# A change to a kernel

A Trainium2 kernel in Tile. Each change is traced through the code before it is run; then its result is given, and at the end why.

## The inputs

From the reference program:

~~~python
D_MODEL = 2048
BATCH = 1
SEQ = 512
DEPTH = 2
EPS = 1e-6
POOL_WINDOWS = (2, 4, 8, 16)
POOL_GROUPS = len(POOL_WINDOWS)
POOL_WIDTH = D_MODEL // 2
POOL_GC = POOL_WIDTH // POOL_GROUPS
DSA_HEADS = 16
DSA_HEAD_DIM = 64
DSA_WIDTH = DSA_HEADS * DSA_HEAD_DIM
IDX_HEADS = 16
IDX_DIM = 64
DSA_MAX_TOPK = 256
Q_BLOCK = 128
SWA_Q_HEADS = 32
SWA_KV_HEADS = 4
SWA_HEAD_DIM = 64
SWA_WIDTH = SWA_Q_HEADS * SWA_HEAD_DIM
WINDOW = 128
NUM_BUCKETS = 32
MAX_DISTANCE = 1024
BIAS_HEADS = 32
EVEN_SPLITS = (POOL_WIDTH, POOL_WIDTH,
               DSA_WIDTH, DSA_HEAD_DIM, DSA_HEAD_DIM,
               DSA_WIDTH,
               IDX_HEADS * IDX_DIM, IDX_DIM, IDX_HEADS)
EVEN_IN = sum(EVEN_SPLITS)
EVEN_OUT_IN = POOL_WIDTH + DSA_WIDTH
ODD_SPLITS = (SWA_WIDTH, SWA_KV_HEADS * SWA_HEAD_DIM, SWA_KV_HEADS * SWA_HEAD_DIM, SWA_WIDTH)
ODD_IN = sum(ODD_SPLITS)
kernel_name = "hybrid_pool_dsa_swa_sink_block"
_drawn_inputs = setup_inputs
def setup_inputs(seed: int = 0) -> dict:
    key = jax.random.key(seed)
    ks = jax.random.split(key, 16)
    n_even = (DEPTH + 1) // 2
    n_odd = DEPTH // 2
    nrm = jax.random.normal
    f32 = jnp.float32
    return {
        "x": nrm(ks[0], (BATCH, SEQ, D_MODEL), f32),
        "rel_bias": 0.5 * nrm(ks[1], (NUM_BUCKETS, BIAS_HEADS), f32),
        "even_norm": 1.0 + 0.02 * nrm(ks[2], (n_even, D_MODEL), f32),
        "even_w_in": nrm(ks[3], (n_even, D_MODEL, EVEN_IN), f32) * D_MODEL ** -0.5,
        "even_pool_w": nrm(ks[4], (n_even, POOL_GROUPS, POOL_GC, POOL_GC), f32) * POOL_GC ** -0.5,
        "even_pool_scale": 1.0 + 0.02 * nrm(ks[5], (n_even, POOL_WIDTH), f32),
        "even_q_gain": 1.0 + 0.02 * nrm(ks[6], (n_even, DSA_HEAD_DIM), f32),
        "even_k_gain": 1.0 + 0.02 * nrm(ks[7], (n_even, DSA_HEAD_DIM), f32),
        "even_w_out": nrm(ks[8], (n_even, EVEN_OUT_IN, D_MODEL), f32) * EVEN_OUT_IN ** -0.5,
        "odd_norm": 1.0 + 0.02 * nrm(ks[9], (n_odd, D_MODEL), f32),
        "odd_w_in": nrm(ks[10], (n_odd, D_MODEL, ODD_IN), f32) * D_MODEL ** -0.5,
        "odd_q_gain": 1.0 + 0.02 * nrm(ks[11], (n_odd, SWA_HEAD_DIM), f32),
        "odd_k_gain": 1.0 + 0.02 * nrm(ks[12], (n_odd, SWA_HEAD_DIM), f32),
        "odd_sinks": nrm(ks[13], (n_odd, SWA_Q_HEADS), f32),
        "odd_w_out": nrm(ks[14], (n_odd, SWA_WIDTH, D_MODEL), f32) * SWA_WIDTH ** -0.5,
    }
def setup_inputs(seed=0):
    import zlib
    import numpy as np
    out = dict(_drawn_inputs(seed))
    spreads = {}
    factors = {'even_norm': 4.275,
     'even_pool_scale': 7.772,
     'even_q_gain': 8.0,
     'even_k_gain': 8.0,
     'odd_norm': 8.0,
     'odd_q_gain': 8.0,
     'odd_k_gain': 8.0,
     'odd_sinks': 43.528}
    for name, (base, spread) in spreads.items():
        noise = np.random.default_rng([zlib.crc32(name.encode()), seed]).standard_normal(out[name].shape)
        drawn = base * np.exp(spread * noise) if base else spread * noise
        out[name] = jnp.asarray(drawn.astype(out[name].dtype))
    for name, factor in factors.items():
        out[name] = (out[name] * factor).astype(out[name].dtype)
    return out
~~~

## The kernel

This version passes the check below. Parts that the changes do not touch are left out, as marked.

~~~python
import math
from contextlib import ExitStack
import numpy as np
import concourse.bass as bass
import concourse.tile as tile
from concourse import mybir
from concourse.masks import make_identity
from concourse._compat import with_exitstack
F32 = mybir.dt.float32
F32R = mybir.dt.float32r
BF16 = mybir.dt.bfloat16
AF = mybir.ActivationFunctionType
OP = mybir.AluOpType
AX = mybir.AxisListType
P = 128
T = 512
D = 2048
NK = D // P
NT = T // P
# ... lines 20 to 24 left out
E_IN = 5328
O_IN = 4608
P_IN, P_GATE, DQ, DK, D_GATE, IQ, IK = 0, 1024, 2048, 3072, 3200, 4224, 5248
OQ, OK, OG = 0, 2048, 2560
@with_exitstack
def trunk(ctx, tc, x, rel_bias, even_norm, even_w_in, even_pool_w, even_pool_scale, even_q_gain,
# ... lines 31 to 33 left out
    V, S, G, PE = nc.vector, nc.scalar, nc.gpsimd, nc.tensor
    cst = ctx.enter_context(tc.tile_pool(name="cst", bufs=1))
    sb = ctx.enter_context(tc.tile_pool(name="sb", bufs=2))
    ps = ctx.enter_context(tc.tile_pool(name="ps", bufs=1, space=bass.MemoryType.PSUM))
    dr = ctx.enter_context(tc.tile_pool(name="dr", bufs=1, space=bass.MemoryType.DRAM))
# ... lines 39 to 41 left out
    def s2k():
        return sb.tile([P, 512], F32, tag="s2", name="s2", bufs=4)
    def pt():
        return sb.tile([P, 512], F32R, tag="pt", name="pt", bufs=4)
    def ap(a, off, pat):
        return bass.AP(tensor=a.tensor, offset=a.offset + off, ap=pat)
    def rd(t):
        return t.bitcast(F32)
    x2 = x.rearrange("b t d -> (b t) d")
    o2 = out.rearrange("b t d -> (b t) d")
    w_in0 = even_w_in.rearrange("l k c -> (l k) c")
    w_in1 = odd_w_in.rearrange("l k c -> (l k) c")
    w_out0 = even_w_out.rearrange("l k c -> (l k) c")
    w_out1 = odd_w_out.rearrange("l k c -> (l k) c")
    RAW, HALVES, AHEAD = 3, 6, 4
    loads, raws, parts = [], {}, {}
    done = {"load": 0, "split": 0}
# ... lines 59 to 61 left out
    def load_to(n):
        while done["load"] < min(n, len(loads)):
            i = done["load"]
            raw = sb.tile([P, 1024], F32, tag="wr", name="wr", bufs=RAW)
            for view, src in loads[i]:
                if src is None:
                    G.memset(view(raw), 0.0)
                else:
                    nc.sync.dma_start(out=view(raw), in_=src)
            raws[i] = raw
            done["load"] += 1
    def split_to(n):
        while done["split"] < min(n, 2 * len(loads)):
            i = done["split"]
            load_to(i // 2 + 1)
            raw = raws[i // 2][:, i % 2 * 512:i % 2 * 512 + 512]
# ... lines 78 to 88 stand in the diff
    def plan_rows(w, ncols, c0, k0):
        return plan([(lambda r: r.rearrange("p (k c) -> p k c", k=2),
# ... lines 91 to 96 stand in the diff
        PE.matmul(o, wh, xl, start=False, stop=False)
        PE.matmul(o, wl, xh, start=False, stop=stop)
    queue, deferred = [], []
    count = {"queued": 0, "done": 0}
    def col_job(acts, w, ncols, c0, finish, hook=None):
        us = [plan_cols(w, ncols, c0, k0) for k0 in (0, 8)]
        def run():
            acc = bank("acc")
            for k in range(NK):
# ... lines 106 to 111 stand in the diff
                if hook:
                    hook(k)
                if k == NK - 1:
                    finish(acc)
                yield
        queue.append(run())
        count["queued"] += NK
    def row_job(acts, w, ncols, c0, banks, finish, hook=None):
        us = [plan_rows(w, ncols, c0, k0) for k0 in range(0, NK, 2)]
        def run():
            acc = [bank(t) for t in banks]
            for k in range(NK):
                n = us[k // 2] + k % 2
# ... lines 125 to 130 stand in the diff
                                  start=(k == 0 and n == 0), stop=(k == NK - 1 and n == 2))
                if hook:
                    hook(k)
                if k == NK - 1:
                    finish(acc)
                yield
        queue.append(run())
        count["queued"] += NK
    def tick():
# ... lines 140 to 146 stand in the diff
                queue.pop(0)
                continue
# ... lines 149 to 162 stand in the diff
            xs[i, c] = sb.tile([P, 512], F32, tag="y", name="xs", bufs=16)
    def load_x(c):
        for i in range(NT):
            nc.sync.dma_start(out=xs[i, c], in_=x2[i * P:(i + 1) * P, c * 512:(c + 1) * 512])
    def small_unit(k0):
        v4 = lambda r: r.rearrange("p (k c) -> p k c", k=4)
        return plan([
            (lambda r: v4(r)[:, :, 208:256], None),
            (lambda r: v4(r)[:, :, 0:128], ap(w_in0, k0 * P * E_IN + DK, [[E_IN, P], [P * E_IN, 4], [1, 128]])),
            (lambda r: v4(r)[:, :, 128:208], ap(w_in0, k0 * P * E_IN + IK, [[E_IN, P], [P * E_IN, 4], [1, 80]])),
# ... lines 173 to 175 left out
    iq_us[0, 0] = plan_cols(w_in0, E_IN, IQ, 0)
    small_us[1] = small_unit(4)
    small_us[2] = small_unit(8)
    iq_us[0, 1] = plan_cols(w_in0, E_IN, IQ, 8)
# ... lines 180 to 187 left out
    gain1 = cst.tile([P, NK], F32, name="gain1")
# ... lines 189 to 206 left out
        V.tensor_scalar(out=pscale, in0=pscale, scalar1=2.0, scalar2=None, op0=OP.mult)
# ... lines 208 to 218 left out
    G.iota(cnt, pattern=[[1, 16]], base=1, channel_multiplier=0, allow_small_or_imprecise_dtypes=True)
    for g, w in enumerate(POOL_W):
        V.tensor_scalar(out=cinv[:, g, :], in0=cnt, scalar1=float(w), scalar2=None, op0=OP.min)
    V.reciprocal(out=cinv, in_=cinv)
# ... lines 223 to 225 left out
        G.tensor_tensor(out=r, in0=v, in1=mhalf[:, :n], op=OP.pow)
        G.tensor_tensor(out=u, in0=r, in1=v, op=OP.mult)
        G.tensor_tensor(out=u, in0=u, in1=r, op=OP.mult)
        G.tensor_scalar(out=u, in0=u, scalar1=-0.5, scalar2=1.5, op0=OP.mult, op1=OP.add)
        o = cst.tile([P, n], F32, name=name, tag="rs_o", bufs=4)
        G.tensor_tensor(out=o, in0=r, in1=u, op=OP.mult)
        return o
    def head_scale(ss, rstd, rstd2, shape, extra, name):
        n = shape[0] * shape[1]
        v = cst.tile([P, n], F32, name=name + "v", tag="rs_v", bufs=2)
        v3 = v.rearrange("p (a b) -> p a b", a=shape[0])
        V.tensor_tensor(out=v3, in0=ss, in1=rstd2[:, :, None].to_broadcast([P, shape[0], shape[1]]),
                        op=OP.mult)
        G.tensor_scalar(out=v, in0=v, scalar1=1.0 / 64, scalar2=EPS, op0=OP.mult, op1=OP.add)
        r = rsqrt(v, n, name)
        o = cst.tile([P, n], F32, name=name + "o", tag="hs_o", bufs=4)
        o3 = o.rearrange("p (a b) -> p a b", a=shape[0])
        G.tensor_tensor(out=o3, in0=r.rearrange("p (a b) -> p a b", a=shape[0]),
                        in1=rstd[:, :, None].to_broadcast([P, shape[0], shape[1]]), op=OP.mult)
        if extra != 1.0:
            G.tensor_scalar(out=o, in0=o, scalar1=extra, scalar2=None, op0=OP.mult)
        return o3
    def token_scales(ssq, name):
        v = cst.tile([P, NT], F32, name=name + "v")
        V.tensor_scalar(out=v, in0=ssq, scalar1=1.0 / D, scalar2=EPS, op0=OP.mult, op1=OP.add)
        r = rsqrt(v, NT, name)
        rstd = cst.tile([P, NT], F32, name=name + "rstd")
        rstd2 = cst.tile([P, NT], F32, name=name + "rstd2")
        rh = cst.tile([P, NT], F32, name=name + "rh")
        G.tensor_copy(out=rstd, in_=r)
        G.tensor_tensor(out=rstd2, in0=rstd, in1=rstd, op=OP.mult)
        G.tensor_scalar(out=rh, in0=rstd, scalar1=0.5, scalar2=None, op0=OP.mult)
        R = cst.tile([P, 512], F32, tag="R", name=name + "R", bufs=1)
        def spread(tag):
            b = bank(tag)
            for i in range(NT):
                PE.matmul(b[:, i * P:(i + 1) * P], rh[:, i:i + 1].to_broadcast([P, P]), ident,
# ... lines 263 to 287 stand in the diff
        return y[k]
# ... lines 289 to 295 stand in the diff
            self.pool, self.off, self.units, self.width = pool, off, units, width
            self.fill, self.products, self.vals, self.sink, self.yk = fill, products, vals, sink, yk
            self.L, self.ob, self.pend = [], {}, None
        def start(self):
            for h in range(2):
                l = self.pool.tile([P, self.off[-1]], F32, tag="L", name="L", bufs=4)
                self.L.append(l)
# ... lines 303 to 311 stand in the diff
                    for part in range(2):
                        PE.matmul(s[:, dst:dst + kn], q[:, h, b * P:(b + 1) * P], kt()[:, part, k0:k0 + kn],
                                  start=part == 0, stop=part == 1)
                for b, dst, n, k0, kn, kt in step:
                    lb = l[:, self.off[b]:self.off[b + 1]]
                    V.scalar_tensor_tensor(out=lb, in0=s[:, dst:dst + n], scalar=rq[:, b, h:h + 1],
                                           in1=grow(h, b, lb), op0=OP.mult, op1=OP.add)
                b0, b1 = step[0][0], step[-1][0] + 1
                m = nmx[:, b0:b1]
                if b1 - b0 == 1:
                    V.reduce_max(out=m, in_=l[:, self.off[b0]:self.off[b1]], axis=AX.X, negate=self.sink is None)
                else:
                    V.reduce_max(out=m, in_=l[:, self.off[b0]:self.off[b1]].rearrange("p (b n) -> p b n", b=b1 - b0),
# ... lines 325 to 343 stand in the diff
                grp = us[n0:n0 + 2]
                if grp:
                    tb = bank("T")
                    for n, u in enumerate(grp):
                        for h in range(2):
                            PE.transpose(tb[:, (2 * n + h) * P:(2 * n + h + 1) * P],
# ... lines 350 to 362 stand in the diff
            for n, u in enumerate(grp):
                half = u[0] // 2
                if half not in self.ob:
                    self.ob[half] = bank("O")
                o = self.ob[half][:, u[0] % 2 * 256:u[0] % 2 * 256 + 256]
                for part in range(2):
                    PE.matmul(o, self.vals(u[2]), (hi, lo)[part][:, n * 256:(n + 1) * 256],
                              start=u[3] and part == 0, stop=u[4] and part == 1)
                if u[4] and u[0] % 2 == 1:
# ... lines 372 to 383 stand in the diff
            sq = s2k()
            S.activation(sq, acc, AF.Square)
            def stats():
# ... lines 387 to 395 stand in the diff
        n = len(pairs)
        for j in range(n + 1):
            before(j)
            lg = vl = iter(())
            if j < n:
                q, rq = qs[j]
                def two(j=j, q=q, rq=rq):
                    for h in range(2):
                        yield from pairs[j].logits(h, q, rq, grow)
                lg = two()
            if j:
                vl = pairs[j - 1].values()
# ... lines 408 to 413 stand in the diff
                spent = max(spent, int(at * total))
                next(g, None)
# ... lines 416 to 425 stand in the diff
    vv = l0.tile([P, NT, P], F32R, name="vv")
    MO = (0, 128, 384, 768, 1280)
    mask = l0.tile([P, 1280], BF16, name="mask")
    G.memset(mask[:, 0:128], 0.0)
    G.affine_select(out=mask[:, 0:128], in_=mask[:, 0:128], compare_op=OP.is_ge, fill=NEG, base=0,
                    pattern=[[-1, P]], channel_multiplier=1)
    mix_scope = tc.tile_pool(name="mix", bufs=1)
    mx = mix_scope.__enter__()
    ikT = mx.tile([P, 2, 512], F32R, name="ikT")
    SO = {1: 0, 2: 256, 3: 640}
    score = mx.tile([P, 1152], F32, name="score")
    G.memset(score, 0.0)
    for b in (1, 2, 3):
        d = score[:, SO[b] + b * P:SO[b] + (b + 1) * P]
        G.affine_select(out=d, in_=d, compare_op=OP.is_ge, fill=NEG, base=0, pattern=[[-1, P]],
                        channel_multiplier=1)
    xT = dr.tile([D, T], F32, name="xT")
    x1 = dr.tile([T, D], F32, name="x1")
    acts = {}
    def x_tile(k):
# ... lines 446 to 450 left out
        V.scalar_tensor_tensor(out=a[:, 1, :], in0=b, scalar=gain0[:, k:k + 1], in1=rd(a[:, 0, :]),
                               op0=OP.mult, op1=OP.subtract)
        keep = s2k()
        V.tensor_copy(out=keep, in_=b)
        nc.sync.dma_start(out=xT[k * P:(k + 1) * P, :], in_=keep)
        acts[k] = a
    small_ps = [bank("S"), bank("S"), bank("T"), bank("T")]
    iq_ps = [bank("acc")]
# ... lines 459 to 461 left out
    for k in range(NK):
# ... lines 463 to 470 left out
        a = acts[k]
        mm3(iq_ps[0], iv[0][:, k % 4, :], iv[1][:, k % 4, :], a[:, 0, :], a[:, 1, :], k == 0, k == NK - 1)
        if k + 2 < NK:
            x_tile(k + 2)
        for i in range(NT):
            for n, (xx, ww) in enumerate(((0, sh), (1, sh), (0, sl))):
                PE.matmul(small_ps[i][:, 0:256], a[:, xx, i * P:(i + 1) * P], ww[:, k % 2, :],
                          start=(k == 0 and n == 0), stop=(k == NK - 1 and n == 2))
        if k == 6:
            load_constants()
        if 2 <= k < 10:
            for m in (2 * (k - 2), 2 * (k - 2) + 1):
                sq = s2k()
                S.activation(sq, xs[m % 4, m // 4], AF.Square, accum_out=ssq_p[:, m % 4, m // 4:m // 4 + 1])
        if k == 10:
            ssq = cst.tile([P, NT], F32, name="ssq")
# ... lines 487 to 497 stand in the diff
            G.memset(a[:, 0:16], 0.0)
            V.tensor_tensor(out=a[:, 16:528], in0=acc, in1=R, op=OP.mult)
            prev, w = a, 1
            for n in range(g + 1):
                t = mx.tile([P, 528], F32, tag="pss", name="pss", bufs=2)
                lo = 2 * w - 1
                G.tensor_tensor(out=t[:, lo:528], in0=prev[:, lo:528], in1=prev[:, lo - w:528 - w], op=OP.add)
                prev, w = t, 2 * w
            d = s2k()
            V.scalar_tensor_tensor(out=d[:, 16:512], in0=prev[:, 32:528], scalar=1.0 / w, in1=a[:, 32:528],
                                   op0=OP.mult, op1=OP.subtract)
# ... lines 509 to 532 stand in the diff
                    mm3(b, ph[:, k, m * P:(m + 1) * P], pl[:, k, m * P:(m + 1) * P], *pooled[g, k],
# ... lines 534 to 540 stand in the diff
        pool_in(g, 0)
        pool_in(g, 1)
        if g == 3:
# ... lines 544 to 553 stand in the diff
        ya[k] = split_tile(y[k], "yh")
    base0 = count["queued"]
    for j in range(8):
        if j < 7:
            q_job(acts, w_in0, E_IN, DQ + (j + 1) * P, qg0, qs0, j + 1, scales)
        gate_job(acts, w_in0, E_IN, D_GATE + j * P, j, R, (lambda k: k < 14 and give(k)) if j == 7 else None)
    h1 = {}
    acts1 = {}
    sums = {}
    def out0_job(m):
        xt = []
        def hook(k):
            if k == 4:
                xt.append(s2k())
                nc.sync.dma_start(out=xt[0], in_=xT[m * P:(m + 1) * P, :])
            if m == NK - 1 and k:
                acts1[k - 1] = split_tile(h1[k - 1], "h1s")
        def finish(acc):
# ... lines 572 to 597 stand in the diff
    for i in range(NT):
        S.activation(sq[:, i * 64:(i + 1) * 64], small_ps[i][:, 0:64], AF.Square, accum_out=ssk[:, i:i + 1])
    rk = head_scale(ssk[:, :, None], rstd, rstd2, (NT, 1), 1.0, "rk0")
    iw = cst.tile([P, NT, 16], F32, name="iw")
    rw = cst.tile([P, NT], F32, name="rw")
    G.tensor_scalar(out=rw, in0=rstd, scalar1=1.0 / 32, scalar2=None, op0=OP.mult)
    kdt = sb.tile([P, NT, 256], F32, tag="qS", name="kdt", bufs=3)
    kds = []
    for i in range(NT):
# ... lines 607 to 609 left out
        kds.append(kd)
        V.tensor_scalar(out=kd3[:, 0, :, :], in0=p[:, None, 128:192].to_broadcast([P, 2, 64]),
                        scalar1=rstd[:, i:i + 1], scalar2=None, op0=OP.mult)
        S.activation(vv[:, i, 0:64], p[:, 64:128], AF.Copy, scale=rstd[:, i:i + 1])
        V.scalar_tensor_tensor(out=vv[:, i, 64:128], in0=p[:, 64:128], scalar=rstd[:, i:i + 1],
                               in1=rd(vv[:, i, 0:64]), op0=OP.mult, op1=OP.subtract)
        V.tensor_scalar(out=iw[:, i, :], in0=p[:, 192:208], scalar1=rstd[:, i:i + 1],
                        scalar2=rw[:, i:i + 1], op0=OP.mult, op1=OP.mult)
    for i in range(NT):
        p, kd3 = small_ps[i], kds[i].rearrange("p (a r d) -> p a r d", a=2, r=2)
        V.scalar_tensor_tensor(out=kd3[:, 1, 0, :], in0=p[:, 0:64], scalar=rk[:, i, 0:1], in1=kg0,
                               op0=OP.mult, op1=OP.mult)
        V.tensor_copy(out=kd3[:, 1, 1, :], in_=kd3[:, 1, 0, :])
    def key_pair():
        for n, t in ((0, ikT), (1, kT)):
# ... lines 625 to 627 left out
            S.copy(t[:, 0, :], b)
            V.tensor_tensor(out=t[:, 1, :], in0=b, in1=rd(t[:, 0, :]), op=OP.subtract)
    pump(8)
    spread("O")
    pump(4)
    key_pair()
    def index_scores(j):
        q = iq_st[j]
        for h in range(2):
            for b in (1, 2, 3):
                n = (b + 1) * P
                s = bank("S")
                for part in range(2):
# ... lines 641 to 650 stand in the diff
    def bias_rows(oh, n0, n1, h0, h1_, dst):
        n, heads = n1 - n0, h1_ - h0
        t = s2k()
        nc.sync.dma_start(out=t[0:33, :n], in_=oh[:, n0:n1])
        def rows():
            b = bank("O")
            PE.matmul(b[0:heads, :n], relb[:, h0:h1_], t[0:33, :n], start=True, stop=True)
            r = s2k()
            S.copy(r[0:heads, :n], b[0:heads, :n])
# ... lines 660 to 666 stand in the diff
        return g
    pump(6)
    for j in range(8):
        while len(iq_st) <= j:
# ... lines 671 to 676 stand in the diff
        c = score[:, SO[b]:SO[b] + (b + 1) * P]
        for _ in range(TOPK // 8):
            m8 = cst.tile([P, 8], F32, tag="m8", name="m8", bufs=2)
            V.max(out=m8, in_=c)
            V.match_replace(out=c, in_to_replace=m8, in_values=c, imm_value=TAKEN)
            pump(2)
            n += 1
            if n % 16 == 4:
                bias_rows(*rows.pop(0))
        V.tensor_scalar(out=mask[:, MO[b]:MO[b + 1]], in0=c, scalar1=-2e38, scalar2=NEG,
                        op0=OP.is_gt, op1=OP.mult)
    while len(y) < 7 or 0 not in qs0:
# ... lines 689 to 694 stand in the diff
    G0 = {}
    def fill0(j):
        def fill(L):
            for h in range(2):
                g = G0.pop((j, h))
                for b in range(NT):
                    n = (b + 1) * P
                    G.tensor_tensor(out=L[h][:, MO[b]:MO[b + 1]], in0=g[:, 512 - n:512],
                                    in1=mask[:, MO[b]:MO[b + 1]], op=OP.add)
        return fill
    def load_bias0(j):
        for h in range(2):
            G0[j, h] = bias_tile(at, rv0, 640, 2 * j + h, 512)
    units0 = [(b, MO[b] + c * P, c, c == 0, c == b) for b in range(NT) for c in range(b + 1)]
    prod0 = [[(b, 0, (b + 1) * P, 0, max((b + 1) * P, 256), lambda: kT)] for b in range(NT)]
    pairs = [Pair(at, NT, MO, units0, 0, fill0(j), prod0, lambda c: vv[:, c, :], yk=8 + j) for j in range(8)]
    load_bias0(0)
    pairs[0].start()
    def before0(j):
        if j + 1 < 8:
# ... lines 715 to 734 stand in the diff
        ssk1 = cst.tile([P, NT, 4], F32, name="ssk1")
        for i in range(NT):
            sq = s2k()
            S.activation(sq[:, 0:256], kv[i][:, 0:256], AF.Square)
            V.reduce_sum(out=ssk1[:, i, :], in_=sq[:, 0:256].rearrange("p (g d) -> p g d", g=4), axis=AX.X)
        rk = head_scale(ssk1, rstd, rstd2, (NT, 4), 1.0, "rk1")
        for i in range(NT):
            src = kv[i][:, 256:512].rearrange("p (g d) -> p g d", g=4)
            S.activation(vv1[:, i, :, 0:64], src, AF.Copy, scale=rstd[:, i:i + 1])
            V.scalar_tensor_tensor(out=vv1[:, i, :, 64:128], in0=src, scalar=rstd[:, i:i + 1],
                                   in1=rd(vv1[:, i, :, 0:64]), op0=OP.mult, op1=OP.subtract)
        for g in range(4):
            for i in range(NT):
                V.scalar_tensor_tensor(out=kn[:, i, g, :], in0=kv[i][:, g * 64:(g + 1) * 64],
                                       scalar=rk[:, i, g:g + 1], in1=kg1, op0=OP.mult, op1=OP.mult)
    def key_tile(g):
# ... lines 751 to 753 left out
        t = l1.tile([P, 2, 512], F32R, tag="kT", name="kT1", bufs=1)
        for h in range(2):
            o = slice(h * 64, h * 64 + 64)
# ... lines 757 to 769 stand in the diff
    base1 = count["queued"]
    q_job(acts1, w_in1, O_IN, OQ + 2 * P, qg1, qs1, 2, scales1)
    for j in range(16):
# ... lines 773 to 779 stand in the diff
    ssq1 = cst.tile([P, NT], F32, name="ssq1")
    V.tensor_copy(out=ssq1, in_=b[:, 0:NT])
# ... lines 782 to 788 stand in the diff
        for h in range(2):
            G1[j, h] = bias_tile(l1, rv1, 512, 2 * j + h, 384)
    units1 = [(b, b * 256 + c * P, max(b - 1, 0) + c if b else 0, c == 0, c == 1 or b == 0)
              for b in range(NT) for c in range(1 if b == 0 else 2)]
    def prods1(g):
        return [[(b, b % 2 * 256, 256, max(b - 1, 0) * P, 256, lambda: kts[g]) for b in (b0, b0 + 1)]
                for b0 in (0, 2)]
    cur = {}
    pairs = []
    for j in range(16):
        pairs.append(Pair(l1, NT, (0, 256, 512, 768, 1024), units1, 0, lambda L: None, prods1(j // 4),
                          lambda c, j=j: vv1[:, c, j // 4, :],
                          sink=lambda h, j=j: sinks[:, 2 * j + h:2 * j + h + 1], yk=j))
# ... lines 802 to 805 left out
    def after1(j):
        if j % 4 == 3 and j < 15:
            key_tile(j // 4 + 1)
# ... lines 809 to 817 stand in the diff
    while 0 not in qs1 or 0 not in kts:
        pump(1)
    res = {}
    def out_job(s, banks):
        def finish(acc):
            for i in range(NT):
                r = res[i]
                V.tensor_tensor(out=r, in0=acc[i], in1=r, op=OP.add)
                nc.sync.dma_start(out=o2[i * P:(i + 1) * P, s * 512:(s + 1) * 512], in_=r)
        def hook(k):
            if k in (8, 9, 10, 11):
                i = k - 8
                res[i] = s2k()
                nc.sync.dma_start(out=res[i], in_=x1[i * P:(i + 1) * P, s * 512:(s + 1) * 512])
        row_job(ya, w_out1, D, s * 512, banks, finish, hook)
    out_job(0, ("acc", "acc", "S", "S"))
    attend(pairs, qs1, grow1,
# ... lines 835 to 841 stand in the diff
        "odd_w_out"]
def _onehots():
    starts = list(range(16)) + [16, 21, 27, 35, 46, 59, 77, 99, 128, 166, 216, 280, 363, 470]
    bucket = lambda n: max(i for i, s in enumerate(starts) if s <= n)
# ... lines 846 to 856 left out
def kernel(**inputs):
# ... lines 858 to 863 left out
    for name, v in given:
        arrays[f"in_{name}"] = v
        args.append(nc.dram_tensor(f"in_{name}", v.shape, mybir.dt.from_np(v.dtype), kind="ExternalInput").ap())
    args.append(nc.dram_tensor("out_0", (1, T, D), F32, kind="ExternalOutput").ap())
# ... lines 868 to 871 left out
~~~

## The check

Each version is built for the chip and then run in the instruction-level simulator with its race detector on. The run must end, and the outputs must be finite and agree with the reference within bounds. A version can fail by a data race, a semaphore race, a deadlock, NaN or inf, wrong values, a read of memory that it has not written, or a refusal by the build. The simulator fills memory that was never written with NaN and refuses most reads of bytes that still belong to an earlier tile. Tile gives a tile its slot at its first write; tiles of one tag take their slots in the order in which the code first writes them, while other ready work may be reordered; a deadlock over slots is found when the kernel is built.

## Change 1, to the kernel above

~~~diff
--- before.py
+++ after.py
@@ -78,11 +78,13 @@
             hi = sb.tile([P, 512], F32R, tag="wh", name="wh", bufs=HALVES)
             lo = sb.tile([P, 512], F32R, tag="wl", name="wl", bufs=HALVES)
             S.copy(hi, raw)
-            V.tensor_tensor(out=lo, in0=raw, in1=rd(hi), op=OP.subtract)
+            later(1, lambda i=i, raw=raw, hi=hi, lo=lo: low_part(i, raw, hi, lo), ("w", i))
             parts[i] = (hi, lo)
             done["split"] += 1
-            if i % 2:
-                load_to(i // 2 + 1 + RAW)
+    def low_part(i, raw, hi, lo):
+        V.tensor_tensor(out=lo, in0=raw, in1=rd(hi), op=OP.subtract)
+        if i % 2:
+            load_to(i // 2 + 1 + RAW)
     def plan_cols(w, ncols, c0, k0):
         return plan([(lambda r: r.rearrange("p (k c) -> p k c", k=8),
                       ap(w, k0 * P * ncols + c0, [[ncols, P], [P * ncols, 8], [1, P]]))])
@@ -91,6 +93,7 @@
                       ap(w, k0 * P * ncols + c0, [[ncols, P], [P * ncols, 2], [1, 512]]))])
     def view(n, k):
         split_to(n + 1)
+        flush(("w", n))
         return [t.rearrange("p (k c) -> p k c", k=k) for t in parts[n]]
     def mm3(o, wh, wl, xh, xl, start, stop):
         PE.matmul(o, wh, xh, start=start, stop=False)
@@ -106,6 +109,7 @@
                 u = us[k // 8] + k % 8 // 4
                 hi, lo = view(u, 4)
                 a = acts[k]
+                flush(("split", id(a)))
                 mm3(acc, hi[:, k % 4, :], lo[:, k % 4, :], a[:, 0, :], a[:, 1, :], k == 0, k == NK - 1)
                 if k % 4 == 0:
                     split_to(u + 1 + AHEAD)
@@ -125,6 +129,7 @@
                 u = view(n, 1)
                 split_to(n + 1 + AHEAD)
                 a = acts[k]
+                flush(("split", id(a)))
                 for i in range(NT):
                     for n, (xx, ww) in enumerate(((0, 0), (1, 0), (0, 1))):
                         PE.matmul(acc[i], a[:, xx, i * P:(i + 1) * P], u[ww][:, 0, :],
@@ -140,7 +145,7 @@
         for d in deferred:
             d[0] -= 1
         while deferred and deferred[0][0] <= 0:
-            deferred.pop(0)[1]()
+            deferred.pop(0)[2]()
     def pump(n):
         while n > 0 and queue:
             if next(queue[0], "end") == "end":
@@ -149,14 +154,17 @@
             n -= 1
             count["done"] += 1
             tick()
-    def drain():
-        while queue:
-            pump(1)
-        while deferred:
-            deferred.pop(0)[1]()
-    def later(n, f):
-        deferred.append([n, f])
-        deferred.sort(key=lambda d: d[0])
+    def pump_to(n):
+        pump(n - count["done"])
+    def later(n, f, tag=None):
+        at = next((i for i, d in enumerate(deferred) if d[0] > n), len(deferred))
+        deferred.insert(at, [n, tag, f])
+    def flush(tag=None):
+        while True:
+            at = next((i for i, d in enumerate(deferred) if tag is None or d[1] == tag), None)
+            if at is None:
+                return
+            deferred.pop(at)[2]()
     xs = {}
     for c in range(4):
         for i in range(NT):
@@ -263,25 +271,34 @@
                           start=True, stop=True)
             S.copy(R, b)
         return rstd, rstd2, R, spread
-    def stack(src, t0, n, scale=None):
+    def stack(src, t0, n, scale=None, then=None):
         q = sb.tile([P, 2, 512], F32R, tag="qS", name="qS", bufs=3)
-        for h in range(2):
-            a, o = slice(h * 64, h * 64 + 64), slice(64 - h * 64, 128 - h * 64)
+        half = [(slice(h * 64, h * 64 + 64), slice(64 - h * 64, 128 - h * 64)) for h in range(2)]
+        for h, (a, o) in enumerate(half):
             if scale is None:
                 S.copy(q[a, h, :n], src[a, t0:t0 + n])
-                V.tensor_tensor(out=q[o, h, :n], in0=src[a, t0:t0 + n], in1=rd(q[a, h, :n]), op=OP.subtract)
             else:
                 S.activation(q[a, h, :n], src[a, t0:t0 + n], AF.Copy, scale=scale[a, 0:1])
-                V.scalar_tensor_tensor(out=q[o, h, :n], in0=src[a, t0:t0 + n], scalar=scale[a, 0:1],
-                                       in1=rd(q[a, h, :n]), op0=OP.mult, op1=OP.subtract)
+        def low():
+            for h, (a, o) in enumerate(half):
+                if scale is None:
+                    V.tensor_tensor(out=q[o, h, :n], in0=src[a, t0:t0 + n], in1=rd(q[a, h, :n]), op=OP.subtract)
+                else:
+                    V.scalar_tensor_tensor(out=q[o, h, :n], in0=src[a, t0:t0 + n], scalar=scale[a, 0:1],
+                                           in1=rd(q[a, h, :n]), op0=OP.mult, op1=OP.subtract)
+            if then:
+                then(q)
+        later(2, low)
         return q
-    def silu(src, R):
+    def silu(src, R, then):
         u = s2k()
+        t = sb.tile([P, 512], F32, tag="gt", name="gt", bufs=2)
         V.tensor_tensor(out=u, in0=src, in1=R, op=OP.mult)
-        t = sb.tile([P, 512], F32, tag="gt", name="gt", bufs=2)
-        S.activation(t, u, AF.Tanh)
-        V.scalar_tensor_tensor(out=t, in0=t, scalar=1.0, in1=u, op0=OP.add, op1=OP.mult)
-        return t
+        later(2, lambda: S.activation(t, u, AF.Tanh))
+        def last():
+            V.scalar_tensor_tensor(out=t, in0=t, scalar=1.0, in1=u, op0=OP.add, op1=OP.mult)
+            then(t)
+        later(4, last)
     y = {}
     def y_tile(k):
         y[k] = sb.tile([P, 512], F32, tag="y", name="y", bufs=16)
@@ -289,7 +306,8 @@
     def split_tile(src, name):
         a = sb.tile([P, 2, 512], F32R, tag="h", name=name, bufs=16)
         S.copy(a[:, 0, :], src)
-        V.tensor_tensor(out=a[:, 1, :], in0=src, in1=rd(a[:, 0, :]), op=OP.subtract)
+        later(2, lambda: V.tensor_tensor(out=a[:, 1, :], in0=src, in1=rd(a[:, 0, :]), op=OP.subtract),
+              ("split", id(a)))
         return a
     class Pair:
         def __init__(self, pool, nb, off, units, width, fill, products, vals, sink=None, yk=0):
@@ -303,9 +321,9 @@
             self.fill(self.L)
         def logits(self, h, q, rq, grow):
             l = self.L[h]
-            nmx = cst.tile([P, NT], F32, tag="nmx", name="nmx", bufs=2)
-            ss = cst.tile([P, NT], F32, tag="ss", name="ss", bufs=2)
-            rs = cst.tile([P, NT], F32, tag="rs", name="rs", bufs=2)
+            nmx = cst.tile([P, NT], F32, tag="nmx", name="nmx", bufs=4)
+            ss = cst.tile([P, NT], F32, tag="ss", name="ss", bufs=4)
+            rs = cst.tile([P, NT], F32, tag="rs", name="rs", bufs=4)
             for step in self.products:
                 s = bank("S")
                 for b, dst, n, k0, kn, kt in step:
@@ -325,19 +343,26 @@
                                  axis=AX.X, negate=self.sink is None)
                 if self.sink is not None:
                     V.tensor_scalar(out=m, in0=m, scalar1=self.sink(h), scalar2=-1.0, op0=OP.max, op1=OP.mult)
-                for b in range(b0, b1):
+                def exps(b0=b0, b1=b1):
+                    for b in range(b0, b1):
+                        lb = l[:, self.off[b]:self.off[b + 1]]
+                        S.activation(lb, lb, AF.Exp, bias=nmx[:, b:b + 1], scale=1.0, accum_out=ss[:, b:b + 1])
+                later(3, exps, self)
+                yield
+            def total():
+                if self.sink is not None:
+                    es = cst.tile([P, NT], F32, tag="es", name="es", bufs=2)
+                    S.activation(es, nmx, AF.Exp, bias=self.sink(h), scale=1.0)
+                    V.tensor_tensor(out=ss, in0=ss, in1=es, op=OP.add)
+                V.reciprocal(out=rs, in_=ss)
+            def norm():
+                for b in range(NT):
                     lb = l[:, self.off[b]:self.off[b + 1]]
-                    S.activation(lb, lb, AF.Exp, bias=nmx[:, b:b + 1], scale=1.0, accum_out=ss[:, b:b + 1])
-                yield
-            if self.sink is not None:
-                es = cst.tile([P, NT], F32, tag="es", name="es", bufs=2)
-                S.activation(es, nmx, AF.Exp, bias=self.sink(h), scale=1.0)
-                V.tensor_tensor(out=ss, in0=ss, in1=es, op=OP.add)
-            V.reciprocal(out=rs, in_=ss)
-            for b in range(NT):
-                lb = l[:, self.off[b]:self.off[b + 1]]
-                S.activation(lb, lb, AF.Copy, scale=rs[:, b:b + 1])
+                    S.activation(lb, lb, AF.Copy, scale=rs[:, b:b + 1])
+            later(5, total, self)
+            later(6, norm, self)
         def values(self):
+            flush(self)
             self.yt = y_tile(self.yk)
             us = self.units
             for n0 in range(0, len(us) + 2, 2):
@@ -350,13 +375,17 @@
                                          self.L[h][:, u[1]:u[1] + P], ident)
                     w = 256 * len(grp)
                     hi, lo = pt(), pt()
-                    S.copy(hi[:, :w], tb[:, :w])
-                    V.tensor_tensor(out=lo[:, :w], in0=tb[:, :w], in1=rd(hi[:, :w]), op=OP.subtract)
+                    def parted(w=w, hi=hi, lo=lo, tb=tb):
+                        S.copy(hi[:, :w], tb[:, :w])
+                        V.tensor_tensor(out=lo[:, :w], in0=tb[:, :w], in1=rd(hi[:, :w]), op=OP.subtract)
                     new = (grp, hi, lo)
                 else:
                     new = None
                 if self.pend:
+                    flush((self, "p"))
                     self.products_of(*self.pend)
+                if new:
+                    later(1, parted, (self, "p"))
                 self.pend = new
                 yield
         def products_of(self, grp, hi, lo):
@@ -372,12 +401,16 @@
                     self.combine(half)
         def combine(self, half):
             o4 = self.ob[half].rearrange("p (b h q) -> p b h q", b=2, h=2)
-            t = sb.tile([P, 2, P], F32, tag="ot", name="ot", bufs=1)
+            t = sb.tile([P, 2, P], F32, tag="ot", name="ot", bufs=2)
             yv = self.yt[:, half * 256:(half + 1) * 256].rearrange("p (b q) -> p b q", b=2)
-            S.copy(t[0:64], o4[64:128, :, 0, :])
-            S.copy(t[64:128], o4[0:64, :, 1, :])
-            V.tensor_tensor(out=yv[0:64], in0=o4[0:64, :, 0, :], in1=t[0:64], op=OP.add)
-            V.tensor_tensor(out=yv[64:128], in0=o4[64:128, :, 1, :], in1=t[64:128], op=OP.add)
+            def copies():
+                S.copy(t[0:64], o4[64:128, :, 0, :])
+                S.copy(t[64:128], o4[0:64, :, 1, :])
+            def adds():
+                V.tensor_tensor(out=yv[0:64], in0=o4[0:64, :, 0, :], in1=t[0:64], op=OP.add)
+                V.tensor_tensor(out=yv[64:128], in0=o4[64:128, :, 1, :], in1=t[64:128], op=OP.add)
+            later(1, copies, (self, "y"))
+            later(2, adds, (self, "y"))
     def q_job(acts, w, ncols, c0, gain, qs, j, scales):
         def finish(acc):
             q = stack(acc, 0, 512, gain)
@@ -387,9 +420,11 @@
                 b = bank("O")
                 for i in range(NT):
                     PE.matmul(b[:, 2 * i:2 * i + 2], sq[:, i * P:(i + 1) * P], halves, start=True, stop=True)
-                rstd, rstd2 = scales()
-                qs[j] = (q, head_scale(b[:, 0:8].rearrange("p (i h) -> p i h", i=NT), rstd, rstd2,
-                                       (NT, 2), 0.125, f"rq{j}"))
+                def scale():
+                    rstd, rstd2 = scales()
+                    qs[j] = (q, head_scale(b[:, 0:8].rearrange("p (i h) -> p i h", i=NT), rstd, rstd2,
+                                           (NT, 2), 0.125, f"rq{j}"))
+                later(1, scale)
             later(8, stats)
         col_job(acts, w, ncols, c0, finish)
     def attend(pairs, qs, grow, pumps, before, after):
@@ -408,6 +443,7 @@
             total = max(0, pumps(j) - count["done"])
             nl, nv = 2 * len(pairs[0].products), len(pairs[0].units) // 2 + 2
             steps = [(0.75 * i / nl, lg) for i in range(nl)] + [(0.15 + 0.8 * i / nv, vl) for i in range(nv)]
+            flush("after")
             spent = 0
             for at, g in sorted(steps, key=lambda t: t[0]):
                 pump(int(at * total) - spent)
@@ -416,10 +452,10 @@
             for g in (lg, vl):
                 for _ in g:
                     pass
+            later(3, lambda j=j: after(j), "after")
             if j + 1 < n:
                 pairs[j + 1].start()
             pump(total - spent)
-            after(j)
     lay0 = tc.tile_pool(name="lay0", bufs=1)
     l0 = lay0.__enter__()
     kT = l0.tile([P, 2, 512], F32R, name="kT")
@@ -487,11 +523,12 @@
             V.reduce_sum(out=ssq, in_=ssq_p, axis=AX.X)
             rstd, rstd2, R, spread = token_scales(ssq, "n0")
     qs0 = {}
-    iq_st = [stack(iq_ps[0], P, 384)]
+    iq_st = []
+    stack(iq_ps[0], P, 384, then=iq_st.append)
     for j in range(1, 8):
-        col_job(acts, w_in0, E_IN, IQ + j * P, lambda acc: iq_st.append(stack(acc, P, 384)))
+        col_job(acts, w_in0, E_IN, IQ + j * P, lambda acc: stack(acc, P, 384, then=iq_st.append))
     pw = even_pool_w.rearrange("l g c d -> (l g c) d")
-    pooled = {}
+    pooled, pws = {}, {}
     def pool_in(g, half):
         def finish(acc):
             a = mx.tile([P, 528], F32, tag="pa", name="pa", bufs=1)
@@ -509,24 +546,26 @@
             G.tensor_tensor(out=d[:, 0:16], in0=prev[:, 16:32], in1=cinv[:, g, :], op=OP.mult)
             G.tensor_tensor(out=d[:, 0:16], in0=d[:, 0:16], in1=a[:, 16:32], op=OP.subtract)
             hi, lo = pt(), pt()
-            S.copy(hi, d)
-            V.tensor_tensor(out=lo, in0=d, in1=rd(hi), op=OP.subtract)
+            def parted():
+                S.copy(hi, d)
+                V.tensor_tensor(out=lo, in0=d, in1=rd(hi), op=OP.subtract)
+            later(9, parted)
             pooled[g, half] = (hi, lo)
-        col_job(acts, w_in0, E_IN, P_IN + (2 * g + half) * P, finish)
-    pws = {}
-    def pool_gate(g, m):
-        def finish(acc):
-            if m == 0:
+            if half == 0:
                 raw = s2k()
                 nc.sync.dma_start(out=raw.rearrange("p (k d) -> p k d", k=2),
                                   in_=ap(pw, g * 256 * 256, [[256, P], [P * 256, 2], [1, 256]]))
                 ph = mx.tile([P, 512], F32R, tag="ph", name="ph", bufs=1)
                 pl = mx.tile([P, 512], F32R, tag="pl", name="pl", bufs=1)
-                S.copy(ph, raw)
-                V.tensor_tensor(out=pl, in0=raw, in1=rd(ph), op=OP.subtract)
+                def weights():
+                    S.copy(ph, raw)
+                    V.tensor_tensor(out=pl, in0=raw, in1=rd(ph), op=OP.subtract)
+                later(12, weights)
                 pws[g] = [t.rearrange("p (k d) -> p k d", k=2) for t in (ph, pl)]
-            gt = silu(acc, R)
-            def mix():
+        col_job(acts, w_in0, E_IN, P_IN + (2 * g + half) * P, finish)
+    def pool_gate(g, m):
+        def finish(acc):
+            def mix(gt):
                 ph, pl = pws[g]
                 b = bank("O")
                 for k in range(2):
@@ -534,7 +573,7 @@
                         k == 0, k == 1)
                 V.scalar_tensor_tensor(out=y_tile(2 * g + m), in0=b, scalar=pscale[:, 2 * g + m:2 * g + m + 1],
                                        in1=gt, op0=OP.mult, op1=OP.mult)
-            later(6, mix)
+            silu(acc, R, mix)
         col_job(acts, w_in0, E_IN, P_GATE + (2 * g + m) * P, finish)
     scales = lambda: (rstd, rstd2)
     for g in range(4):
@@ -544,10 +583,16 @@
             q_job(acts, w_in0, E_IN, DQ, qg0, qs0, 0, scales)
         pool_gate(g, 0)
         pool_gate(g, 1)
-    gates = {}
+    gates, ready = {}, set()
+    def gated(j, k, last):
+        if j in gates and j in ready:
+            ready.discard(j)
+            G.tensor_tensor(out=y[k], in0=y[k], in1=gates.pop(j), op=OP.mult)
+            if k >= last:
+                give(k)
     def gate_job(acts, w, ncols, c0, j, R, hook=None):
         def finish(acc):
-            gates[j] = silu(acc, R)
+            silu(acc, R, lambda t: (gates.__setitem__(j, t), gated(j, 8 + j, 14)))
         col_job(acts, w, ncols, c0, finish, hook)
     ya = {}
     def give(k):
@@ -572,26 +617,37 @@
             t = xt[0]
             V.tensor_tensor(out=t, in0=acc, in1=t, op=OP.add)
             h1[m] = sb.tile([P, 512], F32, tag="y", name="h1", bufs=16)
-            S.activation(h1[m], t, AF.Copy, scale=gain1[:, m:m + 1])
             sq = s2k()
-            S.activation(sq, t, AF.Square)
-            if m == 0:
-                sums[0] = sb.tile([P, 2, 512], F32, tag="qS", name="ssum", bufs=3)[:, 0, :]
-                G.tensor_copy(out=sums[0], in_=sq)
-            else:
-                G.tensor_tensor(out=sums[0], in0=sums[0], in1=sq, op=OP.add)
+            def squares():
+                S.activation(h1[m], t, AF.Copy, scale=gain1[:, m:m + 1])
+                S.activation(sq, t, AF.Square)
+                if m == 0:
+                    sums[0] = sb.tile([P, 2, 512], F32, tag="qS", name="ssum", bufs=3)[:, 0, :]
+                    G.tensor_copy(out=sums[0], in_=sq)
+                else:
+                    G.tensor_tensor(out=sums[0], in0=sums[0], in1=sq, op=OP.add)
+                if m == NK - 1:
+                    acts1[m] = split_tile(h1[m], "h1s")
+            later(1, squares)
             def back():
                 b = bank("T")
                 for i in range(NT):
                     PE.transpose(b[:, i * P:(i + 1) * P], t[:, i * P:(i + 1) * P], ident)
                 st = sb.tile([P, 512], F32, tag="gt", name="st", bufs=2)
-                S.copy(st, b)
-                nc.sync.dma_start(out=ap(x1, m * P, [[D, P], [P * D, NT], [1, P]]),
-                                  in_=st.rearrange("p (i c) -> p i c", i=NT))
+                def keep():
+                    S.copy(st, b)
+                    nc.sync.dma_start(out=ap(x1, m * P, [[D, P], [P * D, NT], [1, P]]),
+                                      in_=st.rearrange("p (i c) -> p i c", i=NT))
+                later(1, keep)
             later(5, back)
         col_job(ya, w_out0, D, m * P, finish, hook)
     for m in range(NK):
         out0_job(m)
+    kv0 = count["queued"]
+    row_job(acts1, w_in1, O_IN, OK, ("acc", "acc", "S", "S"), lambda kv: kv_done(kv))
+    qs1 = {}
+    sc1 = {}
+    scales1 = lambda: (sc1["rstd"], sc1["rstd2"])
     split_to(done["split"] + 2)
     ssk = cst.tile([P, NT], F32, name="ssk")
     sq = s2k()
@@ -641,10 +697,14 @@
                     PE.matmul(s[:, :n], q[:, h, (b - 1) * P:b * P], ikT[:, part, :n],
                               start=part == 0, stop=part == 1)
                 r = s2k()
-                S.activation(r[:, :n], s[:, :n], AF.Relu)
-                c = score[:, SO[b]:SO[b] + n]
-                V.scalar_tensor_tensor(out=c, in0=r[:, :n], scalar=iw[:, b, 2 * j + h:2 * j + h + 1],
-                                       in1=c, op0=OP.mult, op1=OP.add)
+                def relu(r=r, s=s, n=n):
+                    S.activation(r[:, :n], s[:, :n], AF.Relu)
+                def add(r=r, n=n, b=b, h=h):
+                    c = score[:, SO[b]:SO[b] + n]
+                    V.scalar_tensor_tensor(out=c, in0=r[:, :n], scalar=iw[:, b, 2 * j + h:2 * j + h + 1],
+                                           in1=c, op0=OP.mult, op1=OP.add)
+                later(1, relu)
+                later(2, add)
                 yield
     rv0 = dr.tile([16, P, 640], F32, name="rv0")
     rv1 = dr.tile([32, P, 512], F32, name="rv1")
@@ -660,7 +720,7 @@
             for h in range(0, heads, 4):
                 nc.sync.dma_start(out=dst[h0 + h:h0 + h + 4, :, n0:n1],
                                   in_=r[h:h + 4, None, :n].to_broadcast([4, P, n]))
-        later(5, rows)
+        later(14, rows)
     def bias_tile(pool, rv, ncols, h, n):
         g = pool.tile([P, n], F32, tag="G", name="G", bufs=2)
         nc.sync.dma_start(out=g, in_=ap(rv, h * P * ncols + 127, [[ncols - 1, P], [1, n]]))
@@ -671,6 +731,7 @@
             pump(1)
         for _ in index_scores(j):
             pump(2)
+    flush()
     n = 0
     rows = [(onehot0, 0, 512, 0, 16, rv0), (onehot0, 512, 640, 0, 16, rv0), (onehot1, 0, 512, 0, 32, rv1)]
     for b in (1, 2, 3):
@@ -689,6 +750,7 @@
         pump(1)
     while len(y) < 8:
         pump(1)
+    flush()
     mix_scope.__exit__(None, None, None)
     att_scope = tc.tile_pool(name="att0", bufs=1)
     at = att_scope.__enter__()
@@ -715,20 +777,17 @@
             load_bias0(j + 1)
     def after0(j):
         if j:
-            G.tensor_tensor(out=y[7 + j], in0=y[7 + j], in1=gates.pop(j - 1), op=OP.mult)
-            if j >= 7:
-                give(7 + j)
+            ready.add(j - 1)
+            gated(j - 1, 7 + j, 14)
     attend(pairs, qs0, lambda h, b, lb: lb,
            lambda j: base0 + (32 * (j + 1) if j < 7 else 240 + 14 * (j - 7)), before0, after0)
+    flush()
     att_scope.__exit__(None, None, None)
     lay0.__exit__(None, None, None)
-    drain()
-    acts1[NK - 1] = split_tile(h1[NK - 1], "h1s")
     lay1 = tc.tile_pool(name="lay1", bufs=1)
     l1 = lay1.__enter__()
     kn = l1.tile([P, NT, 4, 64], F32, name="kn")
     vv1 = l1.tile([P, NT, 4, P], F32R, name="vv1")
-    sc1 = {}
     kts = {}
     def kv_done(kv):
         rstd, rstd2 = sc1["rstd"], sc1["rstd2"]
@@ -757,13 +816,9 @@
             S.copy(t[o, 0, :], b[0:64])
             V.tensor_tensor(out=t[o, 1, :], in0=b[0:64], in1=rd(t[0:64, 0, :]), op=OP.subtract)
         kts[g] = t
-    row_job(acts1, w_in1, O_IN, OK, ("acc", "acc", "S", "S"), kv_done)
-    qs1 = {}
-    scales1 = lambda: (sc1["rstd"], sc1["rstd2"])
-    R1 = lambda: sc1["R"]
     def gate1_job(j, hook=None):
         def finish(acc):
-            gates[j] = silu(acc, sc1["R"])
+            silu(acc, sc1["R"], lambda t: (gates.__setitem__(j, t), gated(j, j, 14)))
         col_job(acts1, w_in1, O_IN, OG + j * P, finish, hook)
     q_job(acts1, w_in1, O_IN, OQ, qg1, qs1, 0, scales1)
     q_job(acts1, w_in1, O_IN, OQ + P, qg1, qs1, 1, scales1)
@@ -773,7 +828,7 @@
         if j < 13:
             q_job(acts1, w_in1, O_IN, OQ + (j + 3) * P, qg1, qs1, j + 3, scales1)
         gate1_job(j, (lambda k: k < 14 and give(k)) if j == 15 else None)
-    pump(3)
+    pump_to(kv0 + 3)
     b = bank("O")
     for i in range(NT):
         PE.matmul(b[:, i:i + 1], sums[0][:, i * P:(i + 1) * P], ones1, start=True, stop=True)
@@ -782,7 +837,7 @@
     sc1["rstd"], sc1["rstd2"], sc1["R"], spread = token_scales(ssq1, "n1")
     pump(4)
     spread("O")
-    pump(9)
+    pump_to(kv0 + NK + 14)
     key_tile(0)
     G1 = {}
     def load_bias1(j):
@@ -809,9 +864,8 @@
         if j + 1 < 16:
             load_bias1(j + 1)
         if j:
-            G.tensor_tensor(out=y[j - 1], in0=y[j - 1], in1=gates.pop(j - 1), op=OP.mult)
-            if j >= 15:
-                give(j - 1)
+            ready.add(j - 1)
+            gated(j - 1, j - 1, 14)
     def grow1(h, b, lb):
         g = G1[cur["j"], h]
         return g[:, 128:384] if b == 0 else g[:, 0:256]
@@ -835,7 +889,8 @@
            lambda j: base1 + (32 * j + 16 if j < 14 else (456, 480, 494)[j - 14]), before1, after1)
     for s in range(1, 4):
         out_job(s, ("T", "T", "O", "O") if s % 2 else ("acc", "acc", "S", "S"))
-    drain()
+    pump_to(count["queued"])
+    flush()
     lay1.__exit__(None, None, None)
 _INS = ["x", "rel_bias", "even_norm", "even_w_in", "even_pool_w", "even_pool_scale", "even_q_gain",
         "even_k_gain", "even_w_out", "odd_norm", "odd_w_in", "odd_q_gain", "odd_k_gain", "odd_sinks",
~~~

### Trace

1. The diff, hunk by hunk.
 - `split_to`: the low half (`wl`) and the following `load_to` move into `low_part`, queued by `later(1, ..., ("w", i))`.
 - `view`, `col_job`, `row_job`: flushes by tag `("w", n)` and `("split", id(a))`.
 - `tick`, `later`, `flush`, `pump_to`: entries become `[n, tag, f]`; `drain` is gone.
 - `stack`, `silu`, `split_tile`: second halves deferred (`qS`, `gt`, `h`).
 - `Pair`: `exps`, `total`, `norm`, `parted` and the `combine` parts deferred; `nmx`, `ss`, `rs` get 4 slots, `ot` 2.
 - `q_job`, `attend`: `scale` and `after` deferred.
 - Pool, gates, `out0_job`, index scores, `bias_rows`: deferred parts; `gated` added.
 - Layer change: the kv `row_job` is queued earlier, with flushes at the scopes and new pump targets.

2. The deferral list. `later` inserts before the first entry with `d[0] > n`, so the list stays sorted and equal times keep their order. `tick` decrements everything, then pops with `deferred.pop(0)[2]()`. A callback's `later(1, ...)` is inserted with value 1, so it waits for the next tick. `flush` searches again after each pop, so nested additions are safe. Closed.

3. Weights: can a matmul read `wl` before it is written? `view` runs `split_to(n + 1)` then `flush(("w", n))`, ahead of `mm3`. At the first queued job the halves are u=12; `split_to(17)` leaves 12 to 16 live, 5 of `HALVES` = 6. Raw tile 8 is needed for half 16; `split_to(17)` itself runs `load_to(16 // 2 + 1)`, which covers indices 0 to 8. If a DMA into a reused `wr` slot is written ahead of a pending low part, that low part needs its own raw tile, its `wh` tile and a `wl` slot, so no cycle forms. Lines 459-470 are left out, so direct use of `parts` there cannot be excluded.

4. Activations. `split_tile` tags with `id(a)` and both job types flush that tag before their matmuls. The lambda holds `a`, so the id cannot be reused while pending. `acts1[15]` is made in `squares`, `later(1)` from the finish at k=15; the tick after that step runs it, before the kv job's first step. `acts1[0..14]` come from the hook at k=1..15, and `h1[14]` was written by the tick after job 14. Closed.

5. Query tiles. `stack` queues `low` at 2, `stats` at 8, `scale` at 9. In layer 0, q_job(j+1) finishes at base0+32j+16, so `qs0[j+1]` exists by 32j+25, below 32(j+1). In layer 1, q_job(3) finishes at base1+32 and is used in iteration 3. `acc` has a new owner each 16 steps, so the low part two ticks later does not stall a slot cycle.

6. Softmax. The order for one head is `exps` 3, `total` 5, `norm` 6, with `total` queued after the head's last `exps`. `values` starts with `flush(self)`, popping in that order before any transpose of `L`. Two heads of two adjacent pairs fit 4 slots of `nmx`, `ss`, `rs`. `exps` binds b0 and b1 as defaults. Closed.

7. `parted`. At each value step the new transposes are written, then `flush((self, "p"))` completes the previous group before `products_of`. The new `parted` is queued after that flush, so it is not popped too early. Its arguments are bound as defaults. `T` can also hold the bank of `back`, whose `keep` follows one tick later and depends on no newer `T` tile.

8. Does `after(j)` multiply `y` before `adds` writes it? `flush("after")` does not flush the `(self, "y")` entries, so this rests on tick counts. Layer 0: 10 units, nv=7, combine of half 1 at step i=5, at=0.72. With total 32, that is 23, leaving 9 ticks. In iteration 8, total is 14 and 10 are spent, leaving 4 ticks. Layer 1: 7 units, nv=5, last combine at i=4, at=0.79; with total 14, `int(11.06)` = 11, leaving 3 ticks. `copies` needs 1 and `adds` 2. Both precede `after`, which needs 3. Closed.

9. Is `ya[15]` present at the last layer's k=15? No `flush` stands between `attend` and the final pump. Iteration 16 has total 494-480=14 and spent 11, so `pump(total - spent)` makes 3 ticks and `later(3, after)` fires on the third. Gate 15 finishes at 480 and its `last` runs by 484, so `gated` finds both and calls `give(15)`. `give(13)` runs in gate 15's hook at step 477; `after1(14)` was flushed when iteration 15 began, and gate 13 was ready by 452. `ya[14]` comes from `after1(15)` in time for step 494.

10. Layer 0's end. Gate 7 finishes at 240 and its `last` at 243. Iteration 8 stops at 254, so k=14 is not reached before the `flush()` after `attend`, by which time `after0(8)` has given tile 15. `y[13]` is gated by `after0(6)`, flushed at iteration 7's start, while gate 7's hook reads it at step 237.

11. Bias and keys. `load_bias1(j+1)` and `key_tile` sit in `after1(j)`; the next iteration's `flush("after")` precedes the first logits that read `G1` and `kts`. The old `G` and `kT1` readers were emitted by the drained generators. `rows` at 14 is fully flushed before `bias_tile` reads DRAM.

12. Pool. `parted` at 9 and `weights` at 12 follow pool_in's finish; mix(g,0) comes at least 16 steps after pool_in(g,1). The single `ph` slot is rewritten after mix(g-1,1), emitted 4 ticks after its gate. Could `s2` deadlock while `d`, `raw` or bias `t` is held? Their readers need `pt`, `ph` or an `O` bank, and the older owners of those depend on `s2` tiles written earlier. In the 13 steps that `t` is held, at most `d` and `raw` are added, short of four. Index-score `r` tiles are all written before the first `d`, so none of them waits on it. Closed.

13. Top-k and scopes. The `flush()` before the first `V.max` completes every `relu` and `add`; the `mix`, `att0` and `lay0` scopes are closed after a flush.

14. The kv job. `attend` in layer 0 cannot reach it. `pump_to(kv0 + 3)` completes the out jobs and `squares`, so `sums[0]` is whole; `sc1` is set before `kv_done` at kv0+16, and `kv_done` is defined by then. `key_tile(0)` follows at kv0+30. The two `S` banks are free of logits then.

15. Space grows by one `ot` slot of 1024 bytes and a few `[P, NT]` slots; the total cannot be formed. Engines and operands of the moved instructions are unchanged.

16. No fault was found. The riskiest access is the last layer's read of `ya[15]`, closed by `pump(total - spent)` giving exactly three ticks after `later(3, ...)`. Remaining doubt lies in the left-out lines and the slot scheduling. The forecast is a pass.

Verdict before the run: it passes the check (chance of passing: 82 in 100).

### Result

The version passed the check.

## Why change 1 passed

A near version read memory that it had not written, or went out of bounds:

~~~text
RuntimeError: Attempt to read data for sbuf tensor yh_12765 (id: 2197) accessed memory that's potentially conflicting with
  - h1s_7230 (line 305, id: 1254)
~~~

From that version to this one:

~~~diff
--- before.py
+++ after.py
@@ -110,4 +110,5 @@
                 hi, lo = view(u, 4)
                 a = acts[k]
+                flush(("split", id(a)))
                 mm3(acc, hi[:, k % 4, :], lo[:, k % 4, :], a[:, 0, :], a[:, 1, :], k == 0, k == NK - 1)
                 if k % 4 == 0:
@@ -129,4 +130,5 @@
                 split_to(n + 1 + AHEAD)
                 a = acts[k]
+                flush(("split", id(a)))
                 for i in range(NT):
                     for n, (xx, ww) in enumerate(((0, 0), (1, 0), (0, 1))):
~~~

The tightest place is `ya[15]` in the last layer. Iteration 16 has 494 - 480 = 14 steps and spends 11. The deferred `after1(16)` therefore fires on the tick that brings the count to base1+494, and `give(15)` calls `split_tile`. That writes the high half at once and queues the low half with `later(2, ...)`. The first `out_job` reads `ya[15]` at k=15, the 496th step, after only one more tick, so its low half is still pending. In `row_job`, `flush(("split", id(a)))` runs that subtraction before the matmul that reads `a[:, 1, :]`.

The near version lacks that line in `row_job`. Its message names a read of a `yh` tile in bytes that may still belong to an `h1s` tile. Both names come from `split_tile` and share tag `h`, whose 16 slots the second layer's `h1s` tiles filled. The message gives no index. By the counts `ya[15]` is the likely tile, since `ya[14]` is made near base1+477 and read as the 495th step.

The deciding rule comes from the code and the message: the write of a half must be emitted before the read of it, because a read emitted first has no write to wait for.

On a chip. No chip run of this version is shown, and a pass in the simulator leaves that open.

The trace in hindsight. The forecast was right. Step 4 decided it: the job types "flush that tag before their matmuls". Step 16 is false where `ya[15]` is "closed by `pump(total - spent)` giving exactly three ticks": those ticks bring only the high half, and the low half needs two more with one available. Step 9 likewise stops at `give(15)` and leaves the low half out. Steps 9 and 10 are also false where `after1(14)` and `after0(6)` are "flushed" as the next iteration begins: each has six steps left after its `later(3, ...)`, so ticks fire them at base1+453 and base0+221, and the order they argue for still holds. Step 12's "13 steps" is false: `later(14, rows)` holds `t` for 14. The pass settles the doubts about slots and space for the build and simulator. Step 3 left direct use of `parts` open on left-out lines.

To carry over. When the second half of a tile's write is deferred by ticks, count from the latest creation to the first read of that half, and where the ticks fall short, check that a flush of that write precedes the read.
